# Reordering of the block products and weight sums in the projection at the item that opens a half, with the semaphore waits that follow that order

A Trainium2 kernel in raw Bass, reviewed for correctness before it was run.

## The reference

~~~python
import math
import jax
import jax.numpy as jnp
from jax import lax
import numpy as np
D_MODEL = 1024
BATCH = 1
SEQ = 2048
DEPTH = 1
HEAD_DIM = 64
BLOCK_Q = 128
A_KV = 2
A_REP = 3
A_HEADS = A_KV * A_REP
CMP_LEN = 32
CMP_STRIDE = 16
CMP_HIDDEN = 256
SLC_LEN = 64
SLC_TOPN = 8
WIN_A = 512
B_PAIRS = ((128, 1), (512, 4), (2048, 16))
B_HEADS = 4
C_KV = 2
C_REP = 3
C_HEADS = C_KV * C_REP
WIN_C = 128
D_FF = 2816
CONV_W = 3
EPS = 1e-6
MIX_W = (A_HEADS + B_HEADS + C_HEADS) * HEAD_DIM
N_ALIBI = C_HEADS + len(B_PAIRS) * B_HEADS + A_HEADS
B_SLOPE_OFF = C_HEADS
A_SLOPE_OFF = C_HEADS + len(B_PAIRS) * B_HEADS
IN_SIZES = ((A_HEADS * HEAD_DIM,) + (A_KV * HEAD_DIM,) * 6 + (A_HEADS * 3,)
            + (len(B_PAIRS) * B_HEADS * HEAD_DIM,) * 3
            + (C_HEADS * HEAD_DIM, C_KV * HEAD_DIM, C_KV * HEAD_DIM))
D_IN = sum(IN_SIZES)
IN_SPLITS = tuple(sum(IN_SIZES[:i + 1]) for i in range(len(IN_SIZES) - 1))
kernel_name = 'hybrid_nsa_dilated_swa_sink_block'
def alibi_slopes():
    i = np.arange(1, N_ALIBI + 1, dtype=np.float32)
    return jnp.asarray(np.exp2(-8.0 * i / N_ALIBI).astype(np.float32))
def rmsnorm(x, g):
    xf = x.astype(jnp.float32)
    y = xf * lax.rsqrt(jnp.mean(xf * xf, axis=-1, keepdims=True) + EPS)
    return (y * g.astype(jnp.float32)).astype(x.dtype)
def banded_attention(q, k, v, past, slopes, dist_scale, sinks=None):
    n, L, G, R, hd = q.shape
    blk = math.gcd(L, BLOCK_Q)
    nb = L // blk
    npb = -(-past // blk)
    P = npb * blk
    pad = ((0, 0), (P, 0), (0, 0), (0, 0))
    kc = jnp.pad(k, pad).reshape(n, npb + nb, blk, G, hd)
    vc = jnp.pad(v, pad).reshape(n, npb + nb, blk, G, hd)
    kb = jnp.concatenate([kc[:, j:j + nb] for j in range(npb + 1)], axis=2)
    vb = jnp.concatenate([vc[:, j:j + nb] for j in range(npb + 1)], axis=2)
    K = (npb + 1) * blk
    qb = q.reshape(n, nb, blk, G, R, hd)
    s = jnp.einsum('nbqgrd,nbkgd->ngrbqk', qb, kb, preferred_element_type=jnp.float32) * (hd ** -0.5)
    diff = jnp.arange(blk)[:, None] - jnp.arange(K)[None, :] + P
    kpos = (jnp.arange(nb) * blk - P)[:, None, None] + jnp.arange(K)[None, None, :]
    mask = (diff >= 0) & (diff <= past) & (kpos >= 0)
    bias = -slopes.astype(jnp.float32)[:, :, None, None, None] * (diff * dist_scale).astype(jnp.float32)
    s = jnp.where(mask, s + bias, -jnp.inf)
    m = jnp.max(s, axis=-1)
    if sinks is not None:
        sk = sinks.astype(jnp.float32)[:, :, None, None]
        m = jnp.maximum(m, sk)
    p = jnp.exp(s - m[..., None])
    den = jnp.sum(p, axis=-1)
    if sinks is not None:
        den = den + jnp.exp(sk - m)
    o = jnp.einsum('ngrbqk,nbkgd->nbqgrd', p, vb.astype(jnp.float32))
    o = (o / den.transpose(0, 3, 4, 1, 2)[..., None]).reshape(n, L, G, R, hd)
    lse = (m + jnp.log(den)).transpose(0, 3, 4, 1, 2).reshape(n, L, G, R)
    return o.astype(q.dtype), lse
def block_overlap(nc, ns):
    cs = np.arange(nc)[:, None] * CMP_STRIDE
    ss = np.arange(ns)[None, :] * SLC_LEN
    ov = np.minimum(cs + CMP_LEN, ss + SLC_LEN) - np.maximum(cs, ss)
    return (np.clip(ov, 0, None) / CMP_STRIDE).astype(np.float32)
def compress(a, pos, w1, b1, w2):
    n, T, G, hd = a.shape
    n_sub = CMP_LEN // CMP_STRIDE
    nc = T // CMP_STRIDE - n_sub + 1
    ch = a.reshape(n, T // CMP_STRIDE, CMP_STRIDE, G, hd)
    blocks = jnp.concatenate([ch[:, j:j + nc] for j in range(n_sub)], axis=2)
    blocks = blocks + pos[None, None, :, None, :]
    flat = blocks.transpose(0, 1, 3, 2, 4).reshape(n, nc, G, CMP_LEN * hd)
    return jax.nn.gelu(flat @ w1 + b1) @ w2
def nsa_mixer(q, kc_raw, vc_raw, ks, vs, kw, vw, gate_logits, pos,
              k_w1, k_b1, k_w2, v_w1, v_b1, v_w2, slopes):
    n, T, G, R, hd = q.shape
    scale = hd ** -0.5
    t = jnp.arange(T)
    kc = compress(kc_raw, pos, k_w1, k_b1, k_w2)
    vc = compress(vc_raw, pos, v_w1, v_b1, v_w2)
    nc = kc.shape[1]
    c_start = jnp.arange(nc) * CMP_STRIDE
    c_valid = (c_start + CMP_LEN - 1)[None, :] <= t[:, None]
    c_dist = t[:, None] - (c_start + (CMP_LEN - 1) / 2)[None, :]
    s = jnp.einsum('ntgrd,ncgd->ngrtc', q, kc, preferred_element_type=jnp.float32) * scale
    s = jnp.where(c_valid, s - slopes[:, :, None, None] * c_dist, -jnp.inf)
    m = jnp.max(s, axis=-1, keepdims=True)
    p = jnp.exp(s - jnp.where(jnp.isfinite(m), m, 0.0))
    den = jnp.sum(p, axis=-1, keepdims=True)
    p_cmp = p / jnp.where(den > 0, den, 1.0)
    o_cmp = jnp.einsum('ngrtc,ncgd->ntgrd', p_cmp, vc.astype(jnp.float32))
    ns = T // SLC_LEN
    n_sel = min(SLC_TOPN, ns)
    imp = jnp.einsum('ngrtc,cs->ngts', p_cmp, jnp.asarray(block_overlap(nc, ns)))
    j = jnp.arange(ns)[None, :]
    cur = (t // SLC_LEN)[:, None]
    valid = j * SLC_LEN <= t[:, None]
    forced = (j == 0) | (j == cur) | (j == cur - 1)
    score = jnp.where(valid, jnp.where(forced, jnp.inf, imp), -jnp.inf)
    _, idx = lax.top_k(score, n_sel)
    k_blk = ks.reshape(n, ns, SLC_LEN, G, hd).transpose(0, 3, 1, 2, 4)
    v_blk = vs.reshape(n, ns, SLC_LEN, G, hd).transpose(0, 3, 1, 2, 4)
    nqb = T // BLOCK_Q
    q_blocks = q.reshape(n, nqb, BLOCK_Q, G, R, hd).transpose(1, 0, 2, 3, 4, 5)
    i_blocks = idx.reshape(n, G, nqb, BLOCK_Q, n_sel).transpose(2, 0, 1, 3, 4)
    bi = jnp.arange(n)[:, None, None, None]
    gi = jnp.arange(G)[None, :, None, None]
    kk = jnp.arange(SLC_LEN)
    def selected_block(args):
        qb, ib, b = args
        kg = k_blk[bi, gi, ib]
        vg = v_blk[bi, gi, ib]
        tq = b * BLOCK_Q + jnp.arange(BLOCK_Q)
        dist = tq[None, None, :, None, None] - (ib[..., None] * SLC_LEN + kk)
        s = jnp.einsum('nqgrd,ngqjkd->ngrqjk', qb, kg, preferred_element_type=jnp.float32) * scale
        s = jnp.where((dist >= 0)[:, :, None],
                      s - slopes[None, :, :, None, None, None] * dist[:, :, None], -jnp.inf)
        p = jax.nn.softmax(s.reshape(n, G, R, BLOCK_Q, n_sel * SLC_LEN), axis=-1)
        p = p.reshape(n, G, R, BLOCK_Q, n_sel, SLC_LEN)
        return jnp.einsum('ngrqjk,ngqjkd->nqgrd', p, vg.astype(jnp.float32))
    o_slc = lax.map(selected_block, (q_blocks, i_blocks, jnp.arange(nqb)))
    o_slc = o_slc.transpose(1, 0, 2, 3, 4, 5).reshape(n, T, G, R, hd)
    o_win, _ = banded_attention(q, kw, vw, WIN_A - 1, slopes, 1)
    g = jax.nn.sigmoid(gate_logits.astype(jnp.float32)).reshape(n, T, G, R, 3)
    o = g[..., 0:1] * o_cmp + g[..., 1:2] * o_slc + g[..., 2:3] * o_win.astype(jnp.float32)
    return o.reshape(n, T, G * R * hd)
def dilated_mixer(q, k, v, slopes):
    n, T, _, H, hd = q.shape
    outs, lses = [], []
    for p, (w, r) in enumerate(B_PAIRS):
        def fold(a):
            return a.reshape(n, T // r, r, H, hd).transpose(0, 2, 1, 3, 4).reshape(n * r, T // r, H, hd)
        o, lse = banded_attention(fold(q[:, :, p])[:, :, :, None], fold(k[:, :, p]), fold(v[:, :, p]),
                                  w // r, slopes[p * H:(p + 1) * H].reshape(H, 1), r)
        outs.append(o.reshape(n, r, T // r, H, hd).transpose(0, 2, 1, 3, 4).reshape(n, T, H, hd))
        lses.append(lse.reshape(n, r, T // r, H).transpose(0, 2, 1, 3).reshape(n, T, H))
    alpha = jax.nn.softmax(jnp.stack(lses, axis=0), axis=0)
    o = jnp.einsum('pnth,pnthd->nthd', alpha, jnp.stack(outs, axis=0).astype(jnp.float32))
    return o.reshape(n, T, H * hd)
def conv_glu_ffn(h, w_up, conv_w, conv_b, w_down):
    u = h @ w_up
    u = lax.conv_general_dilated(u, conv_w[:, None, :], window_strides=(1,),
                                 padding=[(CONV_W - 1, 0)],
                                 dimension_numbers=('NWC', 'WIO', 'NWC'),
                                 feature_group_count=u.shape[-1]) + conv_b
    a, b = jnp.split(u, 2, axis=-1)
    return (jax.nn.gelu(a, approximate=True) * b) @ w_down
def setup_inputs(seed: int = 0) -> dict:
    key = jax.random.key(seed)
    ks = jax.random.split(key, 20)
    f32 = jnp.float32
    L = DEPTH
    def nrm(k, shape, scale):
        return jax.random.normal(k, shape, f32) * scale
    return {
        'x': nrm(ks[0], (BATCH, SEQ, D_MODEL), 1.0),
        'g_mix_pre': 1.0 + nrm(ks[1], (L, D_MODEL), 0.1),
        'g_mix_post': 1.0 + nrm(ks[2], (L, D_MODEL), 0.1),
        'g_ffn_pre': 1.0 + nrm(ks[3], (L, D_MODEL), 0.1),
        'g_ffn_post': 1.0 + nrm(ks[4], (L, D_MODEL), 0.1),
        'w_in': nrm(ks[5], (L, D_MODEL, D_IN), D_MODEL ** -0.5),
        'cmp_pos': nrm(ks[6], (L, CMP_LEN, HEAD_DIM), 0.5),
        'cmp_k_w1': nrm(ks[7], (L, CMP_LEN * HEAD_DIM, CMP_HIDDEN), (CMP_LEN * HEAD_DIM) ** -0.5),
        'cmp_k_b1': nrm(ks[8], (L, CMP_HIDDEN), 0.02),
        'cmp_k_w2': nrm(ks[9], (L, CMP_HIDDEN, HEAD_DIM), CMP_HIDDEN ** -0.5),
        'cmp_v_w1': nrm(ks[10], (L, CMP_LEN * HEAD_DIM, CMP_HIDDEN), (CMP_LEN * HEAD_DIM) ** -0.5),
        'cmp_v_b1': nrm(ks[11], (L, CMP_HIDDEN), 0.02),
        'cmp_v_w2': nrm(ks[12], (L, CMP_HIDDEN, HEAD_DIM), CMP_HIDDEN ** -0.5),
        'sinks': nrm(ks[13], (L, C_HEADS), 0.5),
        'w_out': nrm(ks[14], (L, MIX_W, D_MODEL), MIX_W ** -0.5),
        'w_up': nrm(ks[15], (L, D_MODEL, 2 * D_FF), D_MODEL ** -0.5),
        'conv_w': nrm(ks[16], (L, CONV_W, 2 * D_FF), CONV_W ** -0.5),
        'conv_b': nrm(ks[17], (L, 2 * D_FF), 0.02),
        'w_down': nrm(ks[18], (L, D_FF, D_MODEL), D_FF ** -0.5),
    }
def reference(x, g_mix_pre, g_mix_post, g_ffn_pre, g_ffn_post, w_in, cmp_pos,
              cmp_k_w1, cmp_k_b1, cmp_k_w2, cmp_v_w1, cmp_v_b1, cmp_v_w2, sinks,
              w_out, w_up, conv_w, conv_b, w_down):
    n, T, _ = x.shape
    slopes = alibi_slopes()
    sl_c = slopes[:C_HEADS].reshape(C_KV, C_REP)
    sl_b = slopes[B_SLOPE_OFF:A_SLOPE_OFF]
    sl_a = slopes[A_SLOPE_OFF:A_SLOPE_OFF + A_HEADS].reshape(A_KV, A_REP)
    for l in range(DEPTH):
        h = rmsnorm(x, g_mix_pre[l])
        z = h @ w_in[l]
        (aq, akc, avc, aks, avs, akw, avw, agate,
         bq, bk, bv, cq, ck, cv) = jnp.split(z, list(IN_SPLITS), axis=-1)
        akv = lambda a: a.reshape(n, T, A_KV, HEAD_DIM)
        o_a = nsa_mixer(aq.reshape(n, T, A_KV, A_REP, HEAD_DIM), akv(akc), akv(avc), akv(aks), akv(avs),
                        akv(akw), akv(avw), agate, cmp_pos[l],
                        cmp_k_w1[l], cmp_k_b1[l], cmp_k_w2[l], cmp_v_w1[l], cmp_v_b1[l], cmp_v_w2[l], sl_a)
        bshape = (n, T, len(B_PAIRS), B_HEADS, HEAD_DIM)
        o_b = dilated_mixer(bq.reshape(bshape), bk.reshape(bshape), bv.reshape(bshape), sl_b)
        o_c, _ = banded_attention(cq.reshape(n, T, C_KV, C_REP, HEAD_DIM),
                                  ck.reshape(n, T, C_KV, HEAD_DIM), cv.reshape(n, T, C_KV, HEAD_DIM),
                                  WIN_C - 1, sl_c, 1, sinks=sinks[l].reshape(C_KV, C_REP))
        o_c = o_c.reshape(n, T, C_HEADS * HEAD_DIM)
        mix = jnp.concatenate([o_a.astype(x.dtype), o_b.astype(x.dtype), o_c.astype(x.dtype)], axis=-1) @ w_out[l]
        x = x + rmsnorm(mix, g_mix_post[l])
        f = conv_glu_ffn(rmsnorm(x, g_ffn_pre[l]), w_up[l], conv_w[l], conv_b[l], w_down[l])
        x = x + rmsnorm(f, g_ffn_post[l])
    return x
_drawn_inputs = setup_inputs
def setup_inputs(seed=0):
    import zlib
    import numpy as np
    out = dict(_drawn_inputs(seed))
    spreads = {}
    factors = {'cmp_k_b1': 51.979, 'cmp_v_b1': 7.574, 'conv_b': 3.531}
    for name, (base, spread) in spreads.items():
        noise = np.random.default_rng([zlib.crc32(name.encode()), seed]).standard_normal(out[name].shape)
        drawn = base * np.exp(spread * noise) if base else spread * noise
        out[name] = jnp.asarray(drawn.astype(out[name].dtype))
    for name, factor in factors.items():
        out[name] = (out[name] * factor).astype(out[name].dtype)
    return out
~~~

## The kernel before

This version passed the check below.

Parts that the change does not touch are left out, as marked.

~~~python
from contextlib import ExitStack
from itertools import zip_longest
import concourse.bass as bass
import numpy as np
from concourse import mybir
F32 = mybir.dt.float32
F32R = mybir.dt.float32r
BF16 = mybir.dt.bfloat16
ACT = mybir.ActivationFunctionType
ALU = mybir.AluOpType
AX = mybir.AxisListType
P = 128
T = 2048
D = 1024
DC = D // P
NT = T // P
HD = 64
NZ = 33
LANE = 128
EPS = 1e-6
NEG = -1e30
def scope(nc, ctx, part):
    ctx.enter_context(nc.cleanup_on_exit())
    def sb(name, shape, dt=F32):
        return ctx.enter_context(nc.sbuf_tensor(part + name, shape, dt))
    def ps(name, shape, dt=F32):
        return ctx.enter_context(nc.psum_tensor(part + name, shape, dt))
    def sem(name):
        return nc.alloc_semaphore(part + name)
    return sb, ps, sem
NV = 10
V0 = 20
LAST_BLOCK = NZ - 1
DIRECT_HEADS = (0, 1, 2, 3, 4, 5, 6, 7, 16, 17)
DIRECT = len(DIRECT_HEADS) * HD + 18
HEADS_A = 5
PAIRS = (("split", 0, 1), ("split", 2, 9), ("plain", 30, 31), ("split", 10, 11), ("folded", 18, 19), ("split", 3, 4),
         ("quarter", 5, 6), ("wide", 26, 27), ("split", 12, 13), ("four", 24, 25), ("folded", 7, 8), ("split", 14, 15),
         ("quarter", 16, 17))
CHUNKS = (5, 6, 7, 4, 0, 1, 2, 3)
CHUNKS_DVE = (5, 7, 1, 3)
CHUNKS_POOL = (6, 4, 0, 2)
CHUNK_FREE = (5, 7, 7, 7, 3, 0, 0, 0)
SINGLE = ("single", LAST_BLOCK, None)
ITEMS = (SINGLE,) + PAIRS + PAIRS + (SINGLE,)
PER_HALF = len(PAIRS) + 1
NI = 2 * PER_HALF
MOVES = tuple(range(3, 19))
PB11, PB21, PB22, PT1, PT4, PT2, PT3 = range(7)
PZ11, PZ12, PZ22, PZS1, PZS2, PZS3, PZS4 = range(7)
PAIR_PRODUCTS = ((0, PZ11, PB11, True), (1, PZS2, PT2, True), (0, PZ12, PB21, False), (2, PZS3, PT3, True),
                 (3, PZS1, PT1, True), (2, PZ22, PT4, False), (3, PZS4, PB22, False))
SINGLE_PRODUCTS = ((0, PZ11, PB11, True), (1, PZ11, PT1, True), (0, PZ12, PB21, False), (1, PZ12, PB22, False))
REGION = 17696
def keep_turning(pe, bank, idt, count):
    for _ in range(count):
        pe.transpose(bank[:, 0:P], idt[:], idt[:])
def load_windows(eng, z_pair, x_raw, x_in, m):
    for g in range(2):
        for odd in range(2):
            eng.dma_start(x_raw[odd * HD:(odd + 1) * HD, m, g, :],
                          z_pair[m, odd, g * HD:(g + 1) * HD, :]).then_inc(x_in[m], 16)
def both_parts(z_parts, row):
    return z_parts[row:row + HD]
def part_twice(z_parts, row, part):
    return z_parts[row:row + HD, part].unsqueeze(1).to_broadcast([HD, 2, T])
def load_first(eng, w1_copy, w1_raw, w1_in, m):
    eng.dma_start(w1_raw[:, m], w1_copy[m].rearrange("(c p) n -> p c n", p=P)).then_inc(w1_in[m], 16)
def twin(nc, keep, name, shape):
    with nc.sbuf_tensor(name + "_f", shape, F32) as plain:
        pass
    return plain, keep.enter_context(nc.sbuf_tensor(name, shape, F32R))
def kind_of(g):
    return ITEMS[g][0]
def total(g, of_pair, of_single):
    return sum(of_single if kind_of(i) == "single" else of_pair for i in range(g))
def split_total(g):
    return sum({"split": 4, "folded": 4, "quarter": 4, "single": 2}.get(kind_of(i), 0) for i in range(g))
def lower_total(g):
    return sum({"split": 3, "folded": 3, "quarter": 3, "single": 1}.get(kind_of(i), 0) for i in range(g))
def turn_total(g):
    return sum({"four": 4, "wide": 8}.get(kind_of(i), 0) for i in range(g))
def stores_before(g, slot):
    per = {"split": (32, 32, 32, 32), "plain": (32, 32, 32, 32), "four": (32, 32, 32, 32), "wide": (64, 64, 64, 64),
           "folded": (32, 0, 32, 0), "quarter": (32, 32, 32, 32), "single": (32, 32, 0, 0)}
    return sum(per[kind_of(i)][slot] for i in range(g))
def project(nc, x, g_pre, idt, ident, w_z, w_v, pos_t, z_hi, z_lo, z_pair, v_heads, gates, w1, w1_copy, w_out, wo_copy, wo_moved,
            ops_f, ops, low, kc, near, x_raw, w1_raw, poss, x2_in, w1_in, pos_in, last_out):
    with ExitStack() as ctx:
# ... lines 90 to 178 left out
        wvh_done = sem("wvh_done")
        wvl_done = [sem("wvl_dve"), sem("wvl_pool")]
        ones_set = sem("ones_set")
        half_done = sem("half_done")
        d_done = sem("d_done")
        taken = sem("taken")
        d_out = [sem("d_out0"), sem("d_out1")]
        raw_in = [sem("raw_in0"), sem("raw_in1")]
        s_done = sem("s_done")
        ah_done = sem("ah_done")
        al_done = sem("al_done")
        a22_done = sem("a22_done")
        p_done = sem("p_done")
        e1_done = sem("e1_done")
        a_free = sem("a_free")
        e2_done = sem("e2_done")
        e3_done = sem("e3_done")
        c22_done = sem("c22_done")
        c21_done = sem("c21_done")
        c12_done = sem("c12_done")
        zhi_done = sem("zhi_done")
        zlo_done = sem("zlo_done")
        v_ones = sem("v_ones")
        v_turned = sem("v_turned")
        v_taken = sem("v_taken")
        w1_moved = sem("w1_moved")
        stored = [sem(f"stored{n}") for n in range(4)]
        blk = ctx.enter_context(nc.Block())
        def products(g):
            return SINGLE_PRODUCTS if kind_of(g) == "single" else PAIR_PRODUCTS
        def p0(g):
            return total(g, 7, 4)
        def raw_through(g):
            return sum(16 if kind_of(i) == "single" else 32 for i in range(g + 1)
                       if i % PER_HALF % 2 == g % PER_HALF % 2)
        def pairs_before(g):
            return total(g, 1, 0)
        def wait_area(eng, g):
            half, n = divmod(g, PER_HALF)
            t_end = 8 * half + 8
            if n == 0:
                eng.wait_ge(t34_done, 4 * half + 3)
            elif n == 1:
                eng.wait_ge(d_done, t_end)
            else:
                eng.wait_ge(p_done, p0(g - 1))
        def wait_stored(eng, g, slots):
            for s in sorted(slots):
                if stores_before(g, s):
                    eng.wait_ge(stored[s], stores_before(g, s))
        def wait_slot(eng, g, s):
            half, n = divmod(g, PER_HALF)
            if n == 0:
                for k in range(2):
                    eng.wait_ge(d_out[k], 64 * 2 * (half + 1))
            slots = {s, s // 2 * 2}
            if kind_of(g) == "folded":
                slots.add(s // 2 * 2 + 1)
            if any(kind_of(i) in ("four", "wide") for i in range(max(g - 2, 0), g)):
# ... lines 238 to 240 left out
        def _(sp):
            def load_x(t):
                k = t % 2
                if t in (8, 9):
                    sp.wait_ge(al_done, total(PER_HALF - 1, 3, 1))
                    sp.wait_ge(a22_done, pairs_before(PER_HALF - 1))
                elif t >= 2:
                    sp.wait_ge(turned, t - 1)
                sp.dma_start(xt[:, k, :], x[t * P:(t + 1) * P, :]).then_inc(x_in[k], 16)
            def load_wv(half, c):
                if half:
                    sp.wait_ge(p_done, p0(PER_HALF - 1) + CHUNK_FREE[c])
                sp.dma_start(wv(c, 1, True), w_v[c]).then_inc(wv_in[c], 16)
            def load_raw(g):
# ... lines 255 to 259 left out
                else:
                    sp.wait_ge(al_done, total(g - 1, 3, 1))
                    if pairs_before(g - 1):
                        sp.wait_ge(a22_done, pairs_before(g - 1))
                raw = raws[n % 2]
                _, p, q = ITEMS[g]
                for i, block in enumerate((p, q) if q is not None else (p,)):
                    sp.dma_start(raw[:, 2 * i:2 * i + 2, :], w_z[block].rearrange("p (b c) n -> p b (c n)", b=2))\
                        .then_inc(raw_in[n % 2], 16)
            def store_direct(t):
# ... lines 270 to 276 left out
            def store_split(g, s):
# ... lines 278 to 280 left out
                rows = slice(block * P, (block + 1) * P)
                order = (0, 1) if kind == "single" else (0, 3, 2, 1)
                if kind == "folded":
                    if s not in (1, 2):
# ... lines 285 to 306 left out
            def store_plain(g, s):
# ... lines 308 to 311 left out
                else:
                    sp.wait_ge({3: c22_done, 2: c21_done}.get(s, c12_done), (g if s == 1 else pairs_before(g)) + 1)
                for odd in range(2):
                    sp.dma_start(z_pair[s // 2, odd, :, n * 256:(n + 1) * 256],
# ... lines 316 to 321 left out
            def store_item(g, s):
                half = g // PER_HALF
                kind, p, q = ITEMS[g]
                if kind == "single" and s > 1:
                    return
                if kind == "plain":
# ... lines 328 to 346 left out
            for half in range(2):
# ... lines 348 to 359 left out
                for g in range(g0, g0 + PER_HALF):
# ... lines 361 to 371 left out
                    if last and half:
                        for s in range(4):
                            sp.wait_ge(stored[s], stores_before(NI - 2, s))
                        sp.wait_ge(w1_moved, 16 * len(MOVES))
                        sp.wait_ge(p_done, p0(NI - 1))
                        load_windows(sp, z_pair, x_raw, x2_in, 0)
                        load_first(sp, w1_copy, w1_raw, w1_in, 0)
# ... lines 379 to 396 left out
        def _(act):
            act.wait_ge(eps_set, 1)
            def root(t):
                k = t % 2
                act.wait_ge(x_in[k], 16 * (t // 2) + 16)
                if t in (8, 9, 10):
                    act.wait_ge(p_done, p0(PER_HALF - 1))
                    squares = area_f[:, 4096:4608].bitcast(BF16)
                elif t in (11, 12):
                    act.wait_ge(p_done, p0(PER_HALF - 1) + 6)
                    squares = area_f[:, 6144:6656].bitcast(BF16)
                else:
# ... lines 409 to 415 left out
            def upper_wv(half, c):
                act.wait_ge(wv_in[c], 16 * half + 16)
                if half:
                    act.wait_ge(p_done, p0(PER_HALF - 1) + CHUNK_FREE[c])
                act.activation(wv(c, 0), wv(c, 1, True), ACT.Copy).then_inc(wvh_done, 1)
            def upper_b(t):
# ... lines 422 to 424 left out
                if i < 4:
                    if half and i == 0:
                        act.wait_ge(p_done, p0(PER_HALF - 1) + 3)
                    dst = ops[:, 8:10, :].rearrange("p k (c n) -> p k c n", n=512)[:, :, :, cols(t)]
                    act.activation(dst, bt.rearrange("p (k c) q -> p k c q", k=2), ACT.Copy).then_inc(bh_done, 1)
                else:
                    if half and i == 4:
                        act.wait_ge(p_done, p0(PER_HALF))
                    act.activation(by_tile(b_hi[PB22])[:, :, cols(t)], bt[:, 4:8], ACT.Copy).then_inc(bh_done, 1)
            def upper_b12(t):
# ... lines 435 to 438 left out
                if half and i == 4:
                    act.wait_ge(p_done, p0(PER_HALF))
                act.activation(t_hi, turned_tile(t)[:, 0:4], ACT.Copy).then_inc(bth_done, 1)
            def take_first(t):
                half, i = divmod(t, 8)
                if half and i == 0:
                    act.wait_ge(al_done, total(PER_HALF, 3, 1))
                    act.wait_ge(a22_done, pairs_before(PER_HALF))
                elif i == 0:
                    act.wait_ge(bl_done, 1)
                elif half and i == 2:
                    act.wait_ge(p_done, p0(PER_HALF))
                act.activation(first_f[:, i, :].rearrange("p (c q) -> p c q", q=P), turned_tile(t), ACT.Copy).then_inc(ff_done, 1)
            def upper_t(t):
# ... lines 453 to 476 left out
            def upper_s12(g):
                if kind_of(g) != "single":
                    act.wait_ge(s_done, 4 * pairs_before(g) + 2)
                    upper_a(g, PZS1, a_tiles(g, PZS1, 1, True))
            def upper_s34(g):
                if kind_of(g) != "single":
                    act.wait_ge(s_done, 4 * pairs_before(g) + 4)
                    upper_a(g, PZS3, a_tiles(g, PZS3, 1, True))
            def upper_a22(g):
                if kind_of(g) != "single":
                    if g % PER_HALF == 0 or kind_of(g - 1) == "single":
                        act.wait_ge(d_done, 8 * (g // PER_HALF) + 8)
                    else:
                        act.wait_ge(p_done, p0(g - 1) + 6)
                    upper_a(g, PZ22, raws[g % PER_HALF % 2][:, 3:4])
            def take_p1(g):
                act.wait_ge(p_done, p0(g) + 1)
                if g:
                    act.wait_ge(c12_done, g)
                act.activation(e, banks[:, 0, :], ACT.Copy).then_inc(e1_done, 1)
            def take_c11(g):
                kind = kind_of(g)
                act.wait_ge(p_done, p0(g) + 3)
                wait_slot(act, g, 0)
                bank = banks[:, 0, :]
# ... lines 502 to 511 left out
            def upper_z(g, s):
                kind = kind_of(g)
                if kind not in ("split", "folded", "quarter", "single") or kind == "single" and s > 1:
                    return
                act.wait_ge({3: c22_done, 2: c21_done}.get(s, c12_done), (g if s == 1 else pairs_before(g)) + 1)
                wait_slot(act, g, s)
                src = lo_slot(s).bitcast(F32)
# ... lines 519 to 592 left out
        def _(pool):
            def lower_wv(half, c):
                pool.wait_ge(wvh_done, 8 * half + CHUNKS.index(c) + 1)
                pool.tensor_tensor(wv(c, 1), wv(c, 1, True), wv(c, 0).bitcast(F32), ALU.subtract).then_inc(wvl_done[1], 1)
            def set_ones(half):
                if half:
                    for s in range(4):
                        pool.wait_ge(stored[s], stores_before(PER_HALF, s))
                for t in (8 * half, 8 * half + 2):
                    pool.memset(heads_out(t)[:, :, :, HD:HD + 1], 1.0).then_inc(ones_set, 1)
            def sums_t(t):
                n = 4 * (t // 8) + t % 4
                lo = [b_sum[i].rearrange("p (c n) -> p c n", n=512)[:, :, cols(t)] for i in range(4)]
                first = first_f[:, t % 4, :].rearrange("p (k c q) -> p k c q", k=2, q=P)
                pool.wait_ge(t12_done, 2 * n + 2)
                pool.tensor_tensor(lo[PT3 - PT1], lo[PT2 - PT1], first[:, 0], ALU.subtract)
                pool.tensor_tensor(lo[PT4 - PT1], first[:, 1], lo[PT2 - PT1], ALU.subtract).then_inc(t34_done, 1)
            def sums_a(g):
                if kind_of(g) == "single":
                    return
                half, n = divmod(g, PER_HALF)
                raw, done = raws[n % 2], 4 * pairs_before(g)
                s1, s2, s3, s4 = (a_tile(g, op, 1, True) for op in (PZS1, PZS2, PZS3, PZS4))
                pool.wait_ge(raw_in[n % 2], raw_through(g))
                if n == 0:
                    pool.wait_ge(half_done, 8 * half + 8)
                else:
                    wait_area(pool, g)
                pool.tensor_tensor(s1, raw[:, 2], raw[:, 3], ALU.add).then_inc(s_done, 1)
                pool.wait_ge(s_done, done + 1)
                pool.tensor_tensor(s2, s1, raw[:, 0], ALU.subtract).then_inc(s_done, 1)
                pool.tensor_tensor(s3, raw[:, 0], raw[:, 2], ALU.subtract).then_inc(s_done, 1)
                pool.wait_ge(s_done, done + 2)
                pool.tensor_tensor(s4, raw[:, 1], s2, ALU.subtract).then_inc(s_done, 1)
            def lower_a22(g):
                if kind_of(g) == "single":
                    return
                pool.wait_ge(ah_done, total(g, 4, 1) + 4)
                pool.tensor_tensor(a_tiles(g, PZ22, 1), raws[g % PER_HALF % 2][:, 3:4], a_tiles(g, PZ22, 0).bitcast(F32),
                                   ALU.subtract).then_inc(a22_done, 1)
            def move(i):
                m, c = divmod(i, len(MOVES) // 2)
                rows = slice(c * (CMP * HD * 2 // len(MOVES)), (c + 1) * (CMP * HD * 2 // len(MOVES)))
                pool.dma_start(w1_copy[m, rows], w1[m, rows]).then_inc(w1_moved, 16)
                rows = slice(i * (D // len(MOVES)), (i + 1) * (D // len(MOVES)))
                pool.dma_start(wo_copy[rows], w_out[rows]).then_inc(wo_moved, 16)
            for half in range(2):
                t0, g0 = 8 * half, PER_HALF * half
                if half == 0:
                    set_ones(0)
                for c in CHUNKS_POOL:
                    lower_wv(half, c)
                if half:
                    set_ones(1)
                for t in range(t0 + 4, t0 + 8):
                    sums_t(t)
                sums_a(g0)
                lower_a22(g0)
                for g in range(g0, g0 + PER_HALF):
                    if g + 1 < g0 + PER_HALF:
                        sums_a(g + 1)
                        lower_a22(g + 1)
                    if g in MOVES:
                        move(MOVES.index(g))
        @blk.vector
        def _(dve):
# ... lines 659 to 681 left out
                    hi, lo = (by_tile(tile[PB22])[:, :, cols(t)] for tile in (b_hi, b_lo))
                    dve.tensor_tensor(lo, bt[:, 4:8], hi.bitcast(F32), ALU.subtract).then_inc(bl_done, 1)
            def lower_b12(t):
                dve.wait_ge(bth_done, 4 * (t // 8) + t % 8 - 3)
                dve.tensor_tensor(t_lo, turned_tile(t)[:, 0:4], t_hi.bitcast(F32), ALU.subtract).then_inc(btl_done, 1)
            def sums_t(t):
                n = 4 * (t // 8) + t % 4
                bt = turned_tile(t)
                t1, t2 = (by_tile(b_sum[i - PT1])[:, :, cols(t)] for i in (PT1, PT2))
                first = first_f[:, t % 4, 0:512].rearrange("p (c q) -> p c q", q=P)
                dve.wait_ge(ff_done, 4 * (t // 8) + t % 4 + 1)
                dve.tensor_tensor(t1, bt[:, 0:4], first, ALU.subtract).then_inc(t12_done, 1)
                dve.wait_ge(t12_done, 2 * n + 1)
                dve.tensor_tensor(t2, bt[:, 4:8], t1, ALU.subtract).then_inc(t12_done, 1)
            def lower_t(t):
                n = 4 * (t // 8) + t % 4
                dve.wait_ge(th_done, n + 1)
                src, dst, hi = (tile.rearrange("p k (c n) -> p k c n", n=512)[:, :, :, cols(t)]
                                for tile in (ops_f[:, 4:8, :], ops[:, 4:8, :], ops[:, 0:4, :]))
                dve.tensor_tensor(dst, src, hi.bitcast(F32), ALU.subtract).then_inc(tl_done, 1)
            def lower_a(g, first):
                if kind_of(g) == "single" and first != PZ11:
                    return
                order = (PZ11, PZS1, PZS3).index(first)
                if g % PER_HALF == 0 and first == PZ11:
                    dve.wait_ge(t34_done, 4 * (g // PER_HALF) + 4)
                dve.wait_ge(ah_done, total(g, 4, 1) + order + 1)
                src = raws[g % PER_HALF % 2][:, 0:2]
                if first == PZS1:
                    dve.wait_ge(s_done, 4 * pairs_before(g) + 4)
                if first != PZ11:
                    src = a_tiles(g, first, 1, True)
                dve.tensor_tensor(a_tiles(g, first, 1), src, a_tiles(g, first, 0).bitcast(F32), ALU.subtract).then_inc(al_done, 1)
            def add_p6(g):
                if kind_of(g) == "single":
                    return
                dve.wait_ge(p_done, p0(g) + 2)
                dve.wait_ge(e1_done, g + 1)
                dve.tensor_tensor(e, banks[:, 1, :], e, ALU.add).then_inc(e2_done, 1)
            def lower_z(g, s):
                kind = kind_of(g)
                if kind not in ("split", "folded", "quarter", "single") or kind == "single" and s > 1:
                    return
                order = (0, 1) if kind == "single" else (0, 3, 2, 1)
                dve.wait_ge(zhi_done, split_total(g) + order.index(s) + 1)
                hi, lo = hi_slot(s), lo_slot(s)
                src = banks[:, 0, :] if s == 0 else lo.bitcast(F32)
                if kind == "folded":
                    hi, lo = folded_slot(st_hi, s), folded_slot(st_lo, s)
                    src = folded(banks[:, 0, :]) if s == 0 else lo.bitcast(F32)
                elif kind == "quarter" and s == 0:
                    hi, lo, src = quarter_slot(hi), quarter_slot(lo), by_quarter(src)
                dve.tensor_tensor(lo, src, hi.bitcast(F32), ALU.subtract).then_inc(zlo_done if s else a_free, 1)
            def add_p7(g):
                if kind_of(g) == "single":
                    return
                dve.wait_ge(p_done, p0(g) + 4)
                if g and kind_of(g - 1) == "wide":
                    dve.wait_ge(v_turned, turn_total(g - 1) + 4)
                else:
                    wait_slot(dve, g, 3)
                dve.wait_ge(e2_done, pairs_before(g) + 1)
                out, bank, left = lo_slot(3).bitcast(F32), banks[:, 2, :], e
                if kind_of(g) == "folded":
                    out, bank, left = folded_slot(st_lo, 3).bitcast(F32), folded(bank), folded(e)
                elif kind_of(g) == "quarter":
                    out, bank, left = quarter_slot(out), by_quarter(bank), by_quarter(left)
                dve.tensor_tensor(out, bank, left, ALU.add).then_inc(e3_done, 1)
            def take(g, s):
                kind = kind_of(g)
                if kind == "single" and s != 1:
                    return
                done = {3: c22_done, 2: c21_done}.get(s, c12_done)
                bank = banks[:, {3: 3, 2: 2}.get(s, 1 if kind == "single" else 3), :]
                dve.wait_ge(p_done, p0(g) + ({3: 5, 2: 6}.get(s, len(products(g)))))
                if s == 3:
                    dve.wait_ge(e3_done, pairs_before(g) + 1)
                elif kind == "single":
                    dve.wait_ge(e1_done, g + 1)
                if s < 3 or kind == "plain":
# ... lines 762 to 866 left out
        def _(pe):
# ... lines 868 to 882 left out
            def direct(t, part):
                half, i = divmod(t, 8)
                if part == 0:
# ... lines 886 to 888 left out
                    elif half:
                        pe.wait_ge(a_free, PER_HALF)
                        pe.wait_ge(e2_done, pairs_before(PER_HALF))
                        if i:
                            pe.wait_ge(c12_done, PER_HALF)
                            pe.wait_ge(c21_done, pairs_before(PER_HALF))
                elif i >= 4:
                    pe.wait_ge(btl_done, 4 * half + i - 3)
                for c in CHUNKS[4 * part:4 * part + 4]:
                    if i == 0:
                        if c in CHUNKS_DVE:
                            pe.wait_ge(wvl_done[0], 4 * half + CHUNKS_DVE.index(c) + 1)
                        else:
                            pe.wait_ge(wvl_done[1], 4 * half + CHUNKS_POOL.index(c) + 1)
                    if i < 4:
                        hi, lo = (by_tile(tile[PB11 if c < 4 else PB21])[:, c % 4, cols(t)] for tile in (b_hi, b_lo))
                    elif c < 4:
                        hi, lo = t_hi[:, c, :], t_lo[:, c, :]
                    else:
                        hi, lo = (by_tile(tile[PB22])[:, c % 4, cols(t)] for tile in (b_hi, b_lo))
                    for n, (a, z) in enumerate(((0, 5 * HD), (5 * HD, DIRECT))):
                        for q, (h, w) in enumerate(((hi, 0), (lo, 0), (hi, 1))):
                            last = pe.matmul(direct_bank(t, n)[:, 0:z - a], h, wv(c, w)[:, a:z],
                                             start=(c == CHUNKS[0] and q == 0), stop=(c == CHUNKS[-1] and q == 2))
                last.then_inc(d_done if part else half_done, 1)
            def product(g, i):
                half, n = divmod(g, PER_HALF)
                single = kind_of(g) == "single"
                bank, a, b, first = products(g)[i]
                if single:
                    pe.wait_ge(al_done, total(g, 3, 1) + 1)
                elif a == PZ22:
                    pe.wait_ge(a22_done, pairs_before(g) + 1)
                else:
                    pe.wait_ge(al_done, total(g, 3, 1) + (1 if a in (PZ11, PZ12) else 2 if a in (PZS1, PZS2) else 3))
                if n == 0 and i == 1:
                    pe.wait_ge(tl_done, 4 * half + 4)
                if first:
                    if n == 0:
                        pe.wait_ge(taken, 8 * half + (7 if bank < 2 else 8))
                    elif bank == 0:
                        pe.wait_ge(a_free, g)
                    elif bank == 1:
                        if kind_of(g - 1) == "single":
                            pe.wait_ge(c12_done, g)
                        else:
                            pe.wait_ge(e2_done, pairs_before(g))
                    elif bank == 2:
                        if pairs_before(g):
                            pe.wait_ge(c21_done, pairs_before(g))
                        if n == 1:
                            pe.wait_ge(taken, 8 * half + 8)
                    else:
                        pe.wait_ge(c12_done, g)
                elif bank == 0:
                    pe.wait_ge(e1_done, g + 1)
                elif bank == 2:
                    pe.wait_ge(e3_done, pairs_before(g) + 1)
                elif bank == 3:
                    pe.wait_ge(c22_done, pairs_before(g) + 1)
                w_hi, w_lo = a_tile(g, a, 0), a_tile(g, a, 1)
                for c in range(4):
                    for q, (w, rows) in enumerate(((w_hi, b_hi[b]), (w_lo, b_hi[b]), (w_hi, b_lo[b]))):
                        last = pe.matmul(banks[:, bank, :], w[:, c * P:(c + 1) * P], rows[:, c * 512:(c + 1) * 512],
                                         start=(first and c == 0 and q == 0), stop=(c == 3 and q == 2),
                                         skip_group_check=not first)
                last.then_inc(p_done, 1)
            def turn_four(g, s):
# ... lines 957 to 960 left out
                else:
                    pe.wait_ge({3: c22_done, 2: c21_done}[s], pairs_before(g) + 1)
                some = lo_slot(s).bitcast(F32).rearrange("p (q r) -> p r q", r=4)
                for t in range(4):
                    last = pe.transpose(banks[:, 4 + s, t * P:(t + 1) * P], some[:, t, :], idt[:])
                last.then_inc(v_turned, 1)
            def turn_wide(g, i):
# ... lines 968 to 970 left out
                else:
                    pe.wait_ge(c22_done, pairs_before(g) + 1)
                    pe.wait_ge(c21_done, pairs_before(g) + 1)
                at = 0 if i else 2
                every = st_lo[:, at:at + 2, :].bitcast(F32).rearrange("p k (l r) -> p r k l", r=NT)
# ... lines 976 to 1012 left out
NH_A = 6
G = 2
R = 3
CMP = 32
STRIDE = 16
NC = T // STRIDE - 1
NS = 32
HID = 256
CW = P + 8 * (NT - 1)
FORCED = 1e30
PICKED = 2e30
def compress(nc, z_pair, w1_copy, b1_t, w2, overlap, x_raw, w_raw, w_hi, poss, x_in, w_in, pos_in, last_out, keys_in, kc_hi, kc_lo, vk, idt,
             z_parts, bias_b, cmp_bias, low, near):
    U = T // 2
    NW = NC + 3
    with ExitStack() as ctx:
# ... lines 1029 to 1091 left out
        def _(pool):
            first = w_hi[:, 0, quarter(0)]
            raw = w_raw[:, 0, quarter(0)]
            pool.wait_ge(w_in[0], 16)
            pool.tensor_scalar(first, raw, 1.0, 1.0, ALU.mult, ALU.mult).then_inc(first_hi, 1)
            pool.wait_ge(first_hi, 1)
            pool.tensor_tensor(raw.bitcast(F32R), raw, first.bitcast(F32), ALU.subtract).then_inc(first_lo, 1)
            pool.memset(kc_hi.bitcast(F32), 0.0).then_inc(zeroed, 1)
            pool.memset(kc_lo.bitcast(F32), 0.0).then_inc(zeroed, 1)
# ... lines 1101 to 1267 left out
SMALL, BIG, SB, TB = 6, 3, 3, 3
NARROW = 5 * P
def attend(nc, idt, z_parts, v_heads, gates, bias_b, bias_c, bias_s, bias_w, own_block, sinks, cmp_bias, pick_bias,
           kc_hi, kc_lo, vk, sel_t, parts, near_parts, o_heads, o_mid, q2, k_hi, k_lo, near, w_small, qm, vs,
           wo_copy, wo_moved, w_rows, w_in, first_o, o_last, keys_in):
    H_A, H_C = 6, 6
    units = attention_units()
    NU = len(units)
    N = NU * NT
# ... lines 1277 to 1973 left out
NF = 22
LAST = (2, 2, 2, 4)
TILES = 4
SLOTS = 6
HALF = T // 2
STEPS = 2 * NF
A11, A12, A22, S1, S2, S3, S4 = range(7)
B11, T3, B21, B22, T1, T2, T4 = range(7)
PRODUCTS = ((0, A11, B11, True, 1, 1), (1, S2, T2, True, 2, 2), (0, A12, B21, False, 1, 4), (2, S3, T3, True, 3, 5),
            (3, S1, T1, True, 3, 3), (2, A22, T4, False, 4, 6), (3, S4, B22, False, 4, 7))
SPLIT_ORDER = (B11, T2, T1, B21, T3, T4, B22)
SUM_AT = {18: 0, 19: 1, 20: 2, 27: 3}
UPPER_AT = {26: 0, 28: 1, 29: 2, 30: 3, 31: 4, 32: 5}
LOWER_AT = {28: 0, 30: 1, 31: 2, 32: 3, 33: 4, 34: 5}
def mix_ffn(nc, idt, o_heads, o_mid, first_o, o_last, w_rows, w_in, x, g_mix_post, g_ffn_pre, g_ffn_post, x1, h2_rest, g_up,
            w_ffn, conv_w, conv_b, e, vk, near, narrow, low, low_f, k_tiles, k_plain, values, out):
    with ExitStack() as ctx:
# ... lines 1991 to 2073 left out
        raw_in = [sem("raw_in0"), sem("raw_in1")]
        s_done = sem("s_done")
        ah_done = sem("ah_done")
        al_done = sem("al_done")
# ... lines 2078 to 2226 left out
        def _(pool):
            def sums_a(n):
                raw = raws[n % 2]
                lo = a_sum(n, 0, 7)
                pool.wait_ge(raw_in[n % 2], 16 * (n // 2) + 16)
# ... lines 2232 to 2239 left out
                else:
                    pool.wait_ge(p_done, 7 * (n - 1))
                pool.tensor_tensor(lo[:, S1], raw[:, 2], raw[:, 3], ALU.add).then_inc(s_done, 1)
                pool.tensor_tensor(lo[:, S3], raw[:, 0], raw[:, 2], ALU.subtract).then_inc(s_done, 1)
                pool.wait_ge(s_done, 4 * n + 1)
                pool.tensor_tensor(lo[:, S2], lo[:, S1], raw[:, 0], ALU.subtract).then_inc(s_done, 1)
            def sum_b(n):
                raw = raws[n % 2]
                lo = a_sum(n, 0, 7)
                pool.wait_ge(s_done, 4 * n + 3)
                pool.tensor_tensor(lo[:, S4], raw[:, 1], lo[:, S2], ALU.subtract).then_inc(s_done, 1)
            def lower_a(n, first, count, src, upper):
                pool.wait_ge(ah_done, 4 * n + upper)
                if src is None:
                    pool.wait_ge(s_done, 4 * n + 4)
                    src = a_sum(n, first, count)
                pool.tensor_tensor(a_lo(n, first, count), src, a_hi(n, first, count).bitcast(F32), ALU.subtract)\
                    .then_inc(al_done, 1)
            def form(n):
                raw = raws[n % 2]
                sums_a(n)
                if n == NF + 1:
                    pool.wait_ge(bl_done, 14)
                if n:
                    lower_a(n, A11, 2, raw[:, 0:2], 1)
                sum_b(n)
                if n == 0:
                    pool.wait_ge(al_done, 1)
                lower_a(n, S1, 2, None, 3)
                lower_a(n, S3, 2, None, 4)
                lower_a(n, A22, 1, raw[:, 3:4], 2)
            def load_rest(i):
                k, part = divmod(i, 2)
# ... lines 2273 to 2289 left out
            for hf in range(2):
# ... lines 2291 to 2306 left out
                for q in range(2 * hf, 2 * hf + 2):
                    t0 = q * TILES
                    if q == 1:
                        raw = raws[NF % 2]
                        sums_a(NF)
                        statistics(t0)
                        lower_a(NF, A11, 2, raw[:, 0:2], 1)
                        statistics(t0 + 1)
                        sum_b(NF)
# ... lines 2316 to 2320 left out
                        pool.wait_ge(out_done, t0 + TILES)
                        lower_a(NF, A22, 1, raw[:, 3:4], 2)
                        continue
                    for t in range(t0, t0 + TILES):
# ... lines 2325 to 2335 left out
        def _(act):
# ... lines 2337 to 2388 left out
            def upper_s12(n):
                act.wait_ge(s_done, 4 * n + 3)
                upper_a(n, S1, 2, a_sum(n, S1, 2))
            def upper_s34(n):
                act.wait_ge(s_done, 4 * n + 4)
                upper_a(n, S3, 2, a_sum(n, S3, 2))
            def bank(n, i):
# ... lines 2396 to 2429 left out
            def split_down(hf, m):
                act.wait_ge(wd_in[m % SLOTS], loads_of(hf, m))
                hi, _, raw = down_w(hf, m)
                act.activation(hi, raw, ACT.Copy).then_inc(wdh_done, 1)
                act.wait_ge(gd_in[m % SLOTS], loads_of(hf, m))
                hi, _, raw = down_g(hf, m)
                act.activation(hi, raw, ACT.Copy).then_inc(gdh_done, 1)
            def squares(t):
                q, i = divmod(t, TILES)
# ... lines 2439 to 2546 left out
        def _(dve):
# ... lines 2548 to 2638 left out
            def split_down(hf, m):
                hi, lo, raw = down_g(hf, m)
                dve.wait_ge(gdh_done, hf * STEPS + m + 1)
                dve.tensor_tensor(lo, raw, hi.bitcast(F32), ALU.subtract).then_inc(gdl_done, 1)
                hi, lo, raw = down_w(hf, m)
                dve.wait_ge(wdh_done, hf * STEPS + m + 1)
                dve.tensor_tensor(lo, raw, hi.bitcast(F32), ALU.subtract).then_inc(wdl_done, 1)
            def finish(t):
                i = t % TILES
# ... lines 2648 to 2889 left out
FOLDS = (1, 4, 16)
Z_WIDTHS = (("aq", 384), ("akc", 128), ("avc", 128), ("aks", 128), ("avs", 128), ("akw", 128), ("avw", 128),
            ("agate", 18), ("bq", 768), ("bk", 768), ("bv", 768), ("cq", 384), ("ck", 128), ("cv", 128))
Z_ORDER = ("aq", "bq", "cq", "aks", "akw", "bk", "avs", "avw", "bv", "cv", "agate", "akc", "avc", "ck")
def layer(nc, x, g_mix_pre, g_mix_post, g_ffn_pre, g_ffn_post, w_z, w_v, pos_t, w1, b1_t, w2, sinks, w_out, w_ffn,
          conv_w, conv_b, ident, cmp_bias, overlap, pick, own_block, bias_s, bias_w, bias_c, bias_b, out):
    def scratch(name, shape, dt=F32):
        return nc.dram_tensor(name, shape, dt, kind="Internal").ap()
# ... lines 2898 to 2907 left out
    with ExitStack() as keep:
        idt = keep.enter_context(nc.sbuf_tensor("idt", [P, P], F32))
        kc_f, kc = twin(nc, keep, "kc", [P, 2, G, P])
        kc_hi, kc_lo = kc[:, 0], kc[:, 1]
        vk = keep.enter_context(nc.sbuf_tensor("vk", [P, G, HD + 1 + NS], F32))
        near = keep.enter_context(nc.sbuf_tensor("near", [P, 2, NARROW], F32))
        low_f, low = twin(nc, keep, "low", [P, 4, T])
        x2_in = [keep.enter_context(nc.semaphore(f"x2_in{m}")) for m in range(2)]
        w1_in = [keep.enter_context(nc.semaphore(f"w1_in{m}")) for m in range(2)]
        pos_in = keep.enter_context(nc.semaphore("pos_in"))
        wo_moved = keep.enter_context(nc.semaphore("wo_moved"))
        last_out = keep.enter_context(nc.semaphore("last_out"))
        keys_in = keep.enter_context(nc.semaphore("keys_in"))
        o_last = keep.enter_context(nc.semaphore("o_last"))
        with ExitStack() as rows:
            ops_f, ops = twin(nc, rows, "ops", [P, 10, T])
            poss = rows.enter_context(nc.sbuf_tensor("poss", [P, CMP // 2 + 8], F32))
# ... lines 2925 to 2932 left out
        w_in = keep.enter_context(nc.semaphore("w_out_in"))
# ... lines 2934 to 2936 left out
        vs = keep.enter_context(nc.sbuf_tensor("vs", [P, 2, NT, HD + 1], F32))
        values = vs[:].rearrange("p a t d -> p (a t d)").bitcast(F32R)
        with ExitStack() as mid:
            w_small = mid.enter_context(nc.sbuf_tensor("w_small", [P, SMALL, NARROW], F32))
# ... lines 2941 to 2988 left out
def kernel(**inputs):
# ... lines 2990 to 2995 left out
    for name, a in arrays.items():
        a = np.ascontiguousarray(a)
        feeds[f"in_{name}"] = a
        aps[name] = nc.dram_tensor(f"in_{name}", a.shape, mybir.dt.from_np(a.dtype), kind="ExternalInput").ap()
    out = nc.dram_tensor("out", [T, D], F32, kind="ExternalOutput").ap()
# ... lines 3001 to 3004 left out
~~~

## The change

The first pair item of a half should give the tensor engine more work before the activation-side sums and weight sums are ready. Where a pair item opens a half, the tensor engine therefore runs both bank-0 products, `PZ11·PB11` and `PZ12·PB21`, before the first product that needs `PT2`. The Pool engine forms `s4` before `s3`, so that the last reader of `s2` finishes earlier and the Vector engine can split `PZS1` and `PZS2` in place one count sooner. The waits on `p_done`, `s_done` and `tl_done` are moved to match the new order.

~~~diff
--- before.py
+++ after.py
@@ -49,8 +49,9 @@
 PB11, PB21, PB22, PT1, PT4, PT2, PT3 = range(7)
 PZ11, PZ12, PZ22, PZS1, PZS2, PZS3, PZS4 = range(7)
 PAIR_PRODUCTS = ((0, PZ11, PB11, True), (1, PZS2, PT2, True), (0, PZ12, PB21, False), (2, PZS3, PT3, True),
                  (3, PZS1, PT1, True), (2, PZ22, PT4, False), (3, PZS4, PB22, False))
+BORDER_PRODUCTS = tuple(PAIR_PRODUCTS[i] for i in (0, 2, 1, 3, 4, 5, 6))
 SINGLE_PRODUCTS = ((0, PZ11, PB11, True), (1, PZ11, PT1, True), (0, PZ12, PB21, False), (1, PZ12, PB22, False))
 REGION = 17696
 def keep_turning(pe, bank, idt, count):
     for _ in range(count):
@@ -204,9 +205,9 @@
         w1_moved = sem("w1_moved")
         stored = [sem(f"stored{n}") for n in range(4)]
         blk = ctx.enter_context(nc.Block())
         def products(g):
-            return SINGLE_PRODUCTS if kind_of(g) == "single" else PAIR_PRODUCTS
+            return SINGLE_PRODUCTS if kind_of(g) == "single" else BORDER_PRODUCTS if g % PER_HALF == 0 else PAIR_PRODUCTS
         def p0(g):
             return total(g, 7, 4)
         def raw_through(g):
             return sum(16 if kind_of(i) == "single" else 32 for i in range(g + 1)
@@ -620,11 +621,11 @@
                     wait_area(pool, g)
                 pool.tensor_tensor(s1, raw[:, 2], raw[:, 3], ALU.add).then_inc(s_done, 1)
                 pool.wait_ge(s_done, done + 1)
                 pool.tensor_tensor(s2, s1, raw[:, 0], ALU.subtract).then_inc(s_done, 1)
-                pool.tensor_tensor(s3, raw[:, 0], raw[:, 2], ALU.subtract).then_inc(s_done, 1)
                 pool.wait_ge(s_done, done + 2)
                 pool.tensor_tensor(s4, raw[:, 1], s2, ALU.subtract).then_inc(s_done, 1)
+                pool.tensor_tensor(s3, raw[:, 0], raw[:, 2], ALU.subtract).then_inc(s_done, 1)
             def lower_a22(g):
                 if kind_of(g) == "single":
                     return
                 pool.wait_ge(ah_done, total(g, 4, 1) + 4)
@@ -707,16 +708,16 @@
                     dve.wait_ge(t34_done, 4 * (g // PER_HALF) + 4)
                 dve.wait_ge(ah_done, total(g, 4, 1) + order + 1)
                 src = raws[g % PER_HALF % 2][:, 0:2]
                 if first == PZS1:
-                    dve.wait_ge(s_done, 4 * pairs_before(g) + 4)
+                    dve.wait_ge(s_done, 4 * pairs_before(g) + 3)
                 if first != PZ11:
                     src = a_tiles(g, first, 1, True)
                 dve.tensor_tensor(a_tiles(g, first, 1), src, a_tiles(g, first, 0).bitcast(F32), ALU.subtract).then_inc(al_done, 1)
             def add_p6(g):
                 if kind_of(g) == "single":
                     return
-                dve.wait_ge(p_done, p0(g) + 2)
+                dve.wait_ge(p_done, p0(g) + (3 if g % PER_HALF == 0 else 2))
                 dve.wait_ge(e1_done, g + 1)
                 dve.tensor_tensor(e, banks[:, 1, :], e, ALU.add).then_inc(e2_done, 1)
             def lower_z(g, s):
                 kind = kind_of(g)
@@ -920,9 +921,9 @@
                 elif a == PZ22:
                     pe.wait_ge(a22_done, pairs_before(g) + 1)
                 else:
                     pe.wait_ge(al_done, total(g, 3, 1) + (1 if a in (PZ11, PZ12) else 2 if a in (PZS1, PZS2) else 3))
-                if n == 0 and i == 1:
+                if n == 0 and b == PT2:
                     pe.wait_ge(tl_done, 4 * half + 4)
                 if first:
                     if n == 0:
                         pe.wait_ge(taken, 8 * half + (7 if bank < 2 else 8))
~~~

## The check

The check is the build for the chip, then a run in the instruction-level simulator with its race detector on. The run must end, and the outputs must be finite and agree with the reference within bounds. The ways it can end:

A. it passes
B. a data race: two accesses to the same memory (SBUF, PSUM or DRAM) that nothing orders, a PSUM bank conflict among them
C. a semaphore race: a wait that different increments can meet, or an increment or clear that is not ordered with a wait and can change what the wait sees
D. deadlock or hang: instructions wait on each other for ever, whether the build finds the cycle, the simulator stops, or the run times out
E. NaN or inf turns up in an output or on the way
F. wrong values: finite, but they differ from the reference by more than the check allows
G. a read of memory that was never written or still holds another tile's data, or an access out of bounds
H. the build refuses the kernel: no space, an operand or instruction that the hardware rules do not allow, or a check of the builder such as low-precision accumulation
I. the chip stops the program with an error

## The review, before the run

`ITEMS = (SINGLE,) + PAIRS + PAIRS + (SINGLE,)` with `PER_HALF = 14`. Item 0 is a single, items 1–26 are pairs, and item 27 is a single. `g % PER_HALF == 0` therefore selects g=0 (single) and g=14 (split pair). `BORDER_PRODUCTS` is used only at g=14.

**Order of sums on Pool.** `s_done` now counts s1, s2, s4, s3.
- `upper_s12` waits for +2, which still means s1 and s2. `upper_s34` waits for +4, which covers s3 and s4.
- `lower_a(g, PZS1)` overwrites S1 and S2 in place. The last Pool reader of S2 is `s4`, now the third increment, so +3 is enough. The late `s3` touches only raw 0, raw 2 and its own tile.
- `s4` still waits `done + 2` before it reads s2.
- Raw reuse waits for all three `al_done` of the earlier item. The third follows `upper_s34`, hence `s_done` +4, hence s3. Safe.

**Counts at g=14.**
- The order gives bank 0 at +1 and +2, bank 1 at +3, bank 2 at +4, bank 3 at +5, bank 2 at +6 and bank 3 at +7.
- `add_p6` reads bank 1 and now waits +3, which is right.
- `take_c11` waits +3 although bank 0 is complete at +2, which is late but safe.
- `add_p7` (+4) and `take` (+5, +6, +7) use unchanged positions. So does `upper_a22` of g=15, which waits `p0(14) + 6` for `PZ22`.

**Deadlock at g=14.** Product 1 now waits `e1_done` 15. `take_p1(14)` needs only `p_done` +1 and `c12_done` 14, and neither depends on product 1. The visible ACT work that could precede it waits on counts such as `s_done`, `d_done` or `p0(14)`. No cycle is visible.

**PSUM.** The accumulating bank-0 product waits for `e1_done`, so `take_p1` has read P1 first. Bank 1 still waits for `taken`, and the `start` flags follow `first`. Safe.

**The `tl_done` wait.** The condition went from `n == 0 and i == 1` to `n == 0 and b == PT2`.
- At g=14 it fires before `(1, PZS2, PT2, True)`, as it should.
- At g=0 the list is `SINGLE_PRODUCTS`, whose second operands are PB11, PT1, PB21 and PB22. PT2 never appears, so the wait for `tl_done` 4 is gone from the first half.
- Yet product 1 of g=0 is `(1, PZ11, PT1, True)`. It reads all 2048 columns of both `b_hi[PT1]` and `b_lo[PT1]`.
- The low parts are written by `lower_t` on the Vector engine (`.then_inc(tl_done, 1)`, t = 4..7). The upper parts come from ACT, counted by `th_done`.

What remains before that product is `al_done` ≥ 1 and `taken` ≥ 7. `al_done` 1 comes from `lower_a(0, PZ11)`. It would cover the loss only if `lower_t(7)` precedes that instruction in the Vector stream, since one engine's in-order completion is relied on elsewhere, as with `t34_done`. That part of the stream is not shown.

The visible waits suggest the opposite order.
- `lower_a` has its own `dve.wait_ge(t34_done, 4 * (g // PER_HALF) + 4)`. This would be redundant after `lower_t(7)`, whose `th_done` wait should follow that sum.
- `wait_area` asks only for `t34_done` +3 at n=0, so `PZ11` appears meant to be split while the last T sum is being formed.
- `taken` 7 is not the last of the eight direct takes, and its place relative to `lower_t(7)` is unknown.

If `lower_t(7)` comes after `lower_a(0, PZ11)`, the PE read of `b_lo[PT1]` columns for t=7 is unordered with an in-place Vector write. The upper half may be unordered with ACT as well. A race detector reports this even when the timing is lucky.

Items 1–13 are probably covered by their own `al_done` counts of 2 and above. Shapes, dtypes and numerics are unchanged.

The place that deserves least trust is `if n == 0 and b == PT2` for the single at g=0.

A 0.24, B 0.67, C 0.01, D 0.02, E 0.01, F 0.03, G 0.01, H 0.005, I 0.005

Forecast: B

## The result

The version failed with a data race.

~~~text
RaceCondition: Single-core race (core 0)
READ(ops) without proper synchronization with prior op WRITE(ops) which is DVE instruction #46, but this READ is only synchronized with DVE instructions through #45.
Prior Instruction I-2004 : DVE TensorTensor wait:S[z_th_done]>=4 out=[dt.float32r@ops_set+8576:[[20480, 128], [512, 16], [1, 128]]] in=[dt.float32@ops_f_set+8576:[[20480, 128], [512, 16], [1, 128]], dt.float32@ops_set+384:[[20480, 128], [512, 16], [1, 128]]] op=AluOpType.subtract  update:S[z_tl_done]++1
Current Instruction I-3592 :  PE Matmult out=[dt.float32@z_banks_set+512:[[4096, 128], [1, 512]]] in=[dt.float32r@ops_set+8192:[[20480, 128], [1, 512]], dt.float32r@z_area_set+4096:[[17696, 128], [1, 128]]] start_tensor_calc=False stop_tensor_calc=False tile_size=(128, 128) tile_position=(0, 0) 
~~~

## The repair

A later version passed the same check. Against the failing version:

~~~diff
--- before.py
+++ after.py
@@ -44,19 +44,18 @@
 SINGLE = ("single", LAST_BLOCK, None)
 ITEMS = (SINGLE,) + PAIRS + PAIRS + (SINGLE,)
 PER_HALF = len(PAIRS) + 1
 NI = 2 * PER_HALF
 MOVES = tuple(range(3, 19))
 PB11, PB21, PB22, PT1, PT4, PT2, PT3 = range(7)
 PZ11, PZ12, PZ22, PZS1, PZS2, PZS3, PZS4 = range(7)
 PAIR_PRODUCTS = ((0, PZ11, PB11, True), (1, PZS2, PT2, True), (0, PZ12, PB21, False), (2, PZS3, PT3, True),
                  (3, PZS1, PT1, True), (2, PZ22, PT4, False), (3, PZS4, PB22, False))
-BORDER_PRODUCTS = tuple(PAIR_PRODUCTS[i] for i in (0, 2, 1, 3, 4, 5, 6))
 SINGLE_PRODUCTS = ((0, PZ11, PB11, True), (1, PZ11, PT1, True), (0, PZ12, PB21, False), (1, PZ12, PB22, False))
 REGION = 17696
 def keep_turning(pe, bank, idt, count):
     for _ in range(count):
         pe.transpose(bank[:, 0:P], idt[:], idt[:])
 def load_windows(eng, z_pair, x_raw, x_in, m):
     for g in range(2):
         for odd in range(2):
             eng.dma_start(x_raw[odd * HD:(odd + 1) * HD, m, g, :],
@@ -200,19 +199,19 @@
         zhi_done = sem("zhi_done")
         zlo_done = sem("zlo_done")
         v_ones = sem("v_ones")
         v_turned = sem("v_turned")
         v_taken = sem("v_taken")
         w1_moved = sem("w1_moved")
         stored = [sem(f"stored{n}") for n in range(4)]
         blk = ctx.enter_context(nc.Block())
         def products(g):
-            return SINGLE_PRODUCTS if kind_of(g) == "single" else BORDER_PRODUCTS if g % PER_HALF == 0 else PAIR_PRODUCTS
+            return SINGLE_PRODUCTS if kind_of(g) == "single" else PAIR_PRODUCTS
         def p0(g):
             return total(g, 7, 4)
         def raw_through(g):
             return sum(16 if kind_of(i) == "single" else 32 for i in range(g + 1)
                        if i % PER_HALF % 2 == g % PER_HALF % 2)
         def pairs_before(g):
             return total(g, 1, 0)
         def wait_area(eng, g):
             half, n = divmod(g, PER_HALF)
@@ -710,19 +709,19 @@
                 src = raws[g % PER_HALF % 2][:, 0:2]
                 if first == PZS1:
                     dve.wait_ge(s_done, 4 * pairs_before(g) + 3)
                 if first != PZ11:
                     src = a_tiles(g, first, 1, True)
                 dve.tensor_tensor(a_tiles(g, first, 1), src, a_tiles(g, first, 0).bitcast(F32), ALU.subtract).then_inc(al_done, 1)
             def add_p6(g):
                 if kind_of(g) == "single":
                     return
-                dve.wait_ge(p_done, p0(g) + (3 if g % PER_HALF == 0 else 2))
+                dve.wait_ge(p_done, p0(g) + 2)
                 dve.wait_ge(e1_done, g + 1)
                 dve.tensor_tensor(e, banks[:, 1, :], e, ALU.add).then_inc(e2_done, 1)
             def lower_z(g, s):
                 kind = kind_of(g)
                 if kind not in ("split", "folded", "quarter", "single") or kind == "single" and s > 1:
                     return
                 order = (0, 1) if kind == "single" else (0, 3, 2, 1)
                 dve.wait_ge(zhi_done, split_total(g) + order.index(s) + 1)
                 hi, lo = hi_slot(s), lo_slot(s)
@@ -916,19 +915,19 @@
                 half, n = divmod(g, PER_HALF)
                 single = kind_of(g) == "single"
                 bank, a, b, first = products(g)[i]
                 if single:
                     pe.wait_ge(al_done, total(g, 3, 1) + 1)
                 elif a == PZ22:
                     pe.wait_ge(a22_done, pairs_before(g) + 1)
                 else:
                     pe.wait_ge(al_done, total(g, 3, 1) + (1 if a in (PZ11, PZ12) else 2 if a in (PZS1, PZS2) else 3))
-                if n == 0 and b == PT2:
+                if n == 0 and i == 1:
                     pe.wait_ge(tl_done, 4 * half + 4)
                 if first:
                     if n == 0:
                         pe.wait_ge(taken, 8 * half + (7 if bank < 2 else 8))
                     elif bank == 0:
                         pe.wait_ge(a_free, g)
                     elif bank == 1:
                         if kind_of(g - 1) == "single":
                             pe.wait_ge(c12_done, g)
~~~

## Which parts matter

Each of these was run through the same check:

- only the part of the repair at lines 209 to 209 (from `return SINGLE_PRODUCTS if kind_of(g) == "single" else BORDER_PRODUCTS `) of the failing version: failed with a data race, as before
- only the part of the repair at lines 719 to 719 (from `dve.wait_ge(p_done, p0(g) + (3 if g % PER_HALF == 0 else 2))`) of the failing version: failed with a data race, as before
- only the part of the repair at lines 925 to 925 (from `if n == 0 and b == PT2:`) of the failing version: passed the check

## Why

The fault is the changed condition in `product`. The earlier `if n == 0 and i == 1:` became `if n == 0 and b == PT2:` in front of `pe.wait_ge(tl_done, 4 * half + 4)`.

Two items have `n == 0`: g=0 and g=14. Item 14 is a split pair, whose list holds `(1, PZS2, PT2, True)`, so the wait still fires there. Item 0 is the single. `SINGLE_PRODUCTS` uses PB11, PT1, PB21 and PB22, never PT2, so the wait for `tl_done` 4 vanishes from the first half. Product 1 of item 0, `(1, PZ11, PT1, True)`, still reads `b_lo[PT1]`.

The tool's numbers fit this.
- The prior write waits `S[z_th_done]>=4` and updates `z_tl_done`, so it is `lower_t` with n + 1 = 4, that is n = 3. Taking the T tiles of the first half as t = 4..7, as the Pool loop does, this is t = 7.
- Its output starts at 8576 = 4·2048 + 3·128. That is row 4 of `ops`, columns 384 to 511. The 16 steps of 512 cover the four chunks of rows 4 to 7.
- The reader is a matmul into `banks` at 512, which is bank 1. It reads `ops` 8192 to 8703, chunk c = 0 of row 4, which overlaps 8576 to 8703. With both flags False it fits q = 2, the first pairing that reads `b_lo`.
- Row 4 fits `b_lo[PT1]` if rows 4 to 7 follow the order PT1, PT4, PT2, PT3. The definition of `b_lo` is left out.

Of the waits left before that product, `al_done` ≥ 1 is met by `lower_a(0, PZ11)` on the Vector engine; the code that raises `taken` is left out. The read is synchronized with DVE only through #45 and the write is #46. So the `al_done` increment PE waited for lies at or before #45, ahead of `lower_t(7)` in the Vector stream. Reaching `al_done` 1 therefore says nothing about that split.

Line 925 of the repair, back to `i == 1`, removes the fault, and alone it passed the check. It is a cure. At g=0 the PE now waits for `tl_done` 4, so all four splits have landed before the PT1 product. At g=14, with the border order kept, `i == 1` is `(0, PZ12, PB21, False)`. The wait then comes one product earlier than PT2 needs, and the in-order PE still passes it first.

Lines 209 and 719 have nothing to do with this race; each alone still failed with a data race. By reading, 719 alone would also let `add_p6` at g=14 read bank 1 at count +2, while the border order finishes that bank at +3. No run shows that as a separate report.

Deleting the constant `BORDER_PRODUCTS` is tidying. The changed Pool order of s3 and s4 and the `s_done` +3 wait stay in the repaired version, which passed. The border order with its +3 wait also passed, in the run of line 925 alone.

The evidence does not settle which instruction #45 is. It does not settle what orders the ACT-written upper parts of T for this product; no report names them. It also leaves open whether items 1 to 13 would race without the wait.

## On a chip

It can do harm on a chip, because a skill page (the architecture overview) says engines run in parallel, meet only through semaphores, and make unsynchronised access to the same memory a real hazard. `lower_t` works in place: the `ops_f` input and the `ops` output both start at 8576, so a PE that arrives early would multiply by the whole sum instead of its low remainder and count that term roughly twice in those columns. Whether the timing on a chip would let the PE arrive early is not shown.

## The review in hindsight

The review named the cause and the letter. The deciding step was to evaluate the new condition for each item with `n == 0`, not only for the pair that the change was about: "PT2 never appears, so the wait for `tl_done` 4 is gone from the first half." It then asked what else could order the read. It found `al_done` 1 and inferred from the `t34_done` wait inside `lower_a` that the `PZ11` split precedes `lower_t(7)`. The tool's #45 and #46 bear out that order.

One supporting argument was loose. It says that `PZ11` "appears meant to be split while the last T sum is being formed", but the low half waits for `t34_done` + 4, quoted one bullet earlier, and so runs only after the last T sum. `wait_area` with +3 does not govern that low split. The conclusion did not rest on it. The suspicion about the ACT-written upper half is not confirmed by the report.

The review was also right that the border order, the +3 in `add_p6` and the s3/s4 swap are sound. The run with line 925 alone passed with all three in place.

## What to carry to other kernels

When a wait's condition is rewritten from a position in a list to the operand it protects, evaluate it for every list that can reach that line, including the special item at the start or end. A guard that matches one kind of item can silently drop the wait for another kind that reads the same buffer through a different operand. Then list the waits that remain and check whether the increment behind each comes before the protected write in the writer's own stream, because such an increment cannot cover that write; here `al_done` 1 came before it.
